# A change to a kernel

A Trainium2 kernel in Tile for eight cores. Each change is traced through the code before it is run; then its result is given, and at the end why.

## The inputs

From the reference program:

~~~python
D_MODEL = 2048
BATCH = 1
SEQ = 512
DEPTH = 1
CHUNK = 64
N_META = 16
FRONT_PAD = CHUNK - N_META
Q_BLOCK = 128
EPS = 1e-6
RET_WIDTH = D_MODEL // 2
RET_DV = 128
RET_HEADS = RET_WIDTH // RET_DV
RET_DK = 128
RET_QK = RET_HEADS * RET_DK
DIFF_WIDTH = D_MODEL // 2
DIFF_DH = 64
DIFF_DV = 2 * DIFF_DH
DIFF_HEADS = DIFF_WIDTH // DIFF_DV
DIFF_QK = DIFF_HEADS * 2 * DIFF_DH
MIX_WIDTH = RET_WIDTH + DIFF_WIDTH
IN_SIZES = [RET_QK, RET_QK, RET_WIDTH, RET_WIDTH, DIFF_QK, DIFF_QK, DIFF_WIDTH, DIFF_WIDTH]
IN_WIDTH = sum(IN_SIZES)
kernel_name = 'hymba_retention_diffattn_chunk_causal'
_drawn_inputs = setup_float32
def setup_float32(seed: int = 0) -> dict:
    key = jax.random.key(0)
    ks = jax.random.split(key, 13)
    f32 = jnp.float32
    return {
        'x': jax.random.normal(ks[0], (BATCH, SEQ, D_MODEL), f32),
        'meta_tokens': jax.random.normal(ks[1], (N_META, D_MODEL), f32),
        'norm_g': 1.0 + 0.01 * jax.random.normal(ks[2], (DEPTH, D_MODEL), f32),
        'w_in': jax.random.normal(ks[3], (DEPTH, D_MODEL, IN_WIDTH), f32) * D_MODEL ** -0.5,
        'w_out': jax.random.normal(ks[4], (DEPTH, MIX_WIDTH, D_MODEL), f32) * MIX_WIDTH ** -0.5,
        'ret_norm_g': 1.0 + 0.01 * jax.random.normal(ks[5], (DEPTH, RET_WIDTH), f32),
        'diff_norm_g': 1.0 + 0.01 * jax.random.normal(ks[6], (DEPTH, DIFF_WIDTH), f32),
        'lambda_q1': 0.1 * jax.random.normal(ks[7], (DEPTH, DIFF_DH), f32),
        'lambda_k1': 0.1 * jax.random.normal(ks[8], (DEPTH, DIFF_DH), f32),
        'lambda_q2': 0.1 * jax.random.normal(ks[9], (DEPTH, DIFF_DH), f32),
        'lambda_k2': 0.1 * jax.random.normal(ks[10], (DEPTH, DIFF_DH), f32),
        'final_norm_g': 1.0 + 0.01 * jax.random.normal(ks[11], (D_MODEL,), f32),
    }
def setup_float32(seed=0):
    import zlib
    import numpy as np
    out = dict(_drawn_inputs(seed))
    spreads = {}
    factors = {'norm_g': 5.747,
     'ret_norm_g': 55.812,
     'diff_norm_g': 64.0,
     'lambda_q1': 26.864,
     'lambda_k1': 41.952,
     'lambda_q2': 28.925,
     'lambda_k2': 43.862,
     'final_norm_g': 33.7}
    for name, (base, spread) in spreads.items():
        noise = np.random.default_rng([zlib.crc32(name.encode()), seed]).standard_normal(out[name].shape)
        drawn = base * np.exp(spread * noise) if base else spread * noise
        out[name] = __import__('jax').numpy.asarray(drawn.astype(out[name].dtype))
    for name, factor in factors.items():
        out[name] = (out[name] * factor).astype(out[name].dtype)
    return out
def setup_inputs():
    return {k: jnp.asarray(v).astype(jnp.bfloat16) for k, v in setup_float32(0).items()}
~~~

## The kernel

This version passes the check below.

~~~python
import numpy as np
import ml_dtypes
import concourse.bass as bass
from concourse import mybir
from concourse.libnrt import PhysicalAddress, logical_to_physical_core_id
from concourse.replica_groups import get_dma_mask_from_physical
BF = mybir.dt.bfloat16
U16 = mybir.dt.uint16
F32 = mybir.dt.float32
ACT = mybir.ActivationFunctionType
ALU = mybir.AluOpType
AX = mybir.AxisListType
D = 2048
KT = 16
NM = 16
PIECES = ((0, 2), (2, 4), (4, 8), (8, 12), (12, 14), (14, 16))
EPS = 1e-6
LAM_INIT = 0.8 - 0.6 * float(np.exp(-0.3 * 0))
NEG = -1e30
OCLIP = 2.0**66
OVER = 2.0**108
FSC = 2.0**-22
LMAX = 88.7
LAMCLIP = 2.0**115
def input_shard_spec():
    return {
        "x": (None, ("core_a", "core_b", "hbm"), None),
        "w_out": (None, None, ("core_a", "core_b", "hbm")),
        "ret_norm_g": (None, ("core_a", "core_b", "hbm")),
        "diff_norm_g": (None, ("core_a", "core_b", "hbm")),
        "final_norm_g": (("core_a", "core_b", "hbm"),),
    }
def _tables():
    bf = ml_dtypes.bfloat16
    p = np.arange(128)
    tab = np.zeros((8, 128, 1152), np.float32)
    lin = np.zeros((8, 2, 528), np.float32)
    pos = 48 + np.arange(528)
    for h in range(8):
        s8 = 2.0 ** (2 - h)
        t, s = p[:, None], p[None, :]
        c = np.where(s > t, -2.0 * s8 * (s - t), 0.0)
        c = np.where((t < 64) & (s >= 64), NEG, c)
        tab[h, :, :128] = c
        lg = np.log(np.float32(1.0 - 2.0 ** (-5.0 - h)))
        s, tt = p[:, None], np.arange(512)[None, :]
        dec = np.exp(lg * np.abs(tt - s)) * 128.0**-0.5
        dec = np.where((s >= 64) & (tt < 64), 0.0, dec)
        tab[h, :, 128:640] = dec
        tab[h, :NM, 640:] = np.exp(lg * ((64 + np.arange(512))[None, :] - (48 + np.arange(NM))[:, None])) * 128.0**-0.5
        lin[h, 0] = s8 * 64 * (pos // 64)
        lin[h, 1] = s8 * (pos % 64)
    return tab.astype(bf), lin.astype(bf)
def kernel(tc, ins, outs):
    nc = tc.nc
    out = outs[0]
    x, w_in, w_out = ins["x"], ins["w_in"], ins["w_out"]
    tab_np, lin_np = _tables()
    tab_d = nc.inline_tensor(tab_np, name="tab_const")
    lin_d = nc.inline_tensor(lin_np, name="lin_const")
    def after(inst, other, why):
        tc.add_manual_dep(inst.ins, other.ins.name, mybir.DependencyInfo(mybir.DependencyClass.Sync, mybir.DependencyReason.DATA), reason=why)
    with (
        tc.sbuf_pool(name="const", bufs=1) as cp,
        tc.sbuf_pool(name="work", bufs=3) as wk,
        tc.psum_pool(name="ptr", bufs=2) as ptr,
        tc.psum_pool(name="ppp", bufs=3) as ppp,
        tc.psum_pool(name="pat", bufs=3) as pat,
        tc.manual_schedule(),
    ):
        def psT(shape, nm, dt=BF):
            return ptr.tile(shape, dt, name=nm, tag="tr")
        def psP(shape, nm):
            return ppp.tile(shape, F32, name=nm, tag="pp")
        def psA(shape, nm):
            return pat.tile(shape, F32, name=nm, tag="at")
        xl = cp.tile([80, D], BF, name="xl")
        gv = cp.tile([16, 128], BF, name="gv")
        hgain = cp.tile([128, 2], BF, name="hgain")
        ws = {g: cp.tile([128, KT, 128], BF, name=f"w_{g}") for g in ("rq", "rk", "dq", "dk")}
        wv = cp.tile([128, KT, 256], BF, name="wv")
        wg = cp.tile([128, KT, 256], BF, name="wg")
        wo = cp.tile([128, KT, 256], BF, name="wo")
        tab = cp.tile([128, 1024], BF, name="tab")
        tabc = cp.tile([128, 128], BF, name="tabc")
        xa = cp.tile([64, 8, 256], BF, name="xa")
        xs = cp.tile([128, 4, 256], BF, name="xs")
        gfin = cp.tile([128, 256], BF, name="gfin")
        lqk = cp.tile([1, 4, 64], BF, name="lqk")
        qd0 = cp.tile([128, 512], BF, name="qd0")
        qd1 = cp.tile([128, 512], BF, name="qd1")
        kd0 = cp.tile([128, 528], BF, name="kd0")
        kd1 = cp.tile([128, 528], BF, name="kd1")
        xq = [cp.tile([128, k1 - k0, 528], BF, name=f"xq{q}") for q, (k0, k1) in enumerate(PIECES)]
        mineq = [cp.tile([128, k1 - k0, 64], BF, name=f"mineq{q}") for q, (k0, k1) in enumerate(PIECES)]
        rbc = cp.tile([128, 528], F32, name="rbc")
        rcol = cp.tile([128, 5], F32, name="rcol")
        rs2 = cp.tile([128, 1], F32, name="rs2")
        twin = cp.tile([64, 2, 64], F32, name="twin")
        dup = cp.tile([128, 64], BF, name="dup")
        rc8 = cp.tile([128, 8], F32, name="rc8")
        scl = cp.tile([128, 8, 2], F32, name="scl")
        rhl = cp.tile([128, 8], BF, name="rhl")
        dhl = cp.tile([128, 8, 64], BF, name="dhl")
        oneb = cp.tile([128, 128], BF, name="oneb")
        ev = [cp.tile([128, 8, 2, 128], BF, name=f"ev{i}") for i in range(4)]
        mine = [cp.tile([128, 2, 128], BF, name=f"mine{i}") for i in range(4)]
        fin = [cp.tile([128, 8, 260 if i == 3 else 258], U16, name=f"fin{i}") for i in range(4)]
        def wload(dst, sec, k0=0, k1=KT):
            src = w_in[0, k0 * 128:k1 * 128, bass.ds(pid * 128 + sec * 1024, 128)].rearrange("(k p) c -> p k c", p=128)
            return nc.sync.dma_start(out=dst, in_=src)
        nc.scalar.dma_start(out=xl[0:64, :], in_=x[0, :, :])
        nc.scalar.dma_start(out=gv[0:16, :], in_=ins["norm_g"][0, :].rearrange("(k p) -> k p", p=128))
        nc.scalar.dma_start(out=xl[64:80, :], in_=ins["meta_tokens"][:, :])
        idf = cp.tile([128, 128], F32, name="idf")
        idb = cp.tile([128, 128], BF, name="idb")
        onesf = cp.tile([128, 128], F32, name="onesf")
        mhalf = cp.tile([128, 2], F32, name="mhalf")
        vmT = cp.tile([128, 2, 128], BF, name="vmT")
        nc.gpsimd.memset(idf[:], 0.0)
        nc.gpsimd.affine_select(out=idf[:], in_=idf[:], compare_op=ALU.not_equal, fill=1.0, base=0, pattern=[[-1, 128]], channel_multiplier=1)
        groups = [list(range(8))]
        with tc.collective(replica_groups=groups, shared_outs=[t[:] for t in xq + ev + fin + [xa, rc8]], sems=14) as cc:
            here = pid = nc.partition_id()
            wload(ws["dq"][:, 0:8, :], 4, 0, 8)
            wload(ws["dk"][:, 0:4, :], 5, 0, 4)
            for j, nm in enumerate(("lambda_q1", "lambda_k1", "lambda_q2", "lambda_k2")):
                nc.sync.dma_start(out=lqk[:, j, :], in_=ins[nm][:, :])
            nc.scalar.preload_act_table(ACT.Exp)
            nc.vector.tensor_copy(out=idb[:], in_=idf[:])
            nc.vector.memset(mhalf[:], -0.5)
            nc.vector.memset(onesf[:], 1.0)
            nc.vector.memset(oneb[:], 1.0)
            nc.vector.tensor_copy(out=twin[:], in_=idf[0:64, 0:64].unsqueeze(1).to_broadcast([64, 2, 64]))
            nc.vector.tensor_tensor(out=dup[:], in0=idb[:, 0:64], in1=idb[:, 64:128], op=ALU.add)
            nc.vector.memset(kd1[0:64, :], 0.0)
            gT = cp.tile([128, 18], F32, name="gT")
            ssq = cp.tile([80, 1], F32, name="ssq")
            rs = cp.tile([80, 1], F32, name="rs")
            junk = cp.tile([80, D], BF, name="junk")
            nlam = cp.tile([128, 1], F32, name="nlam")
            dgx = cp.tile([80, 17], F32, name="dgx")
            acc = [psP([128, 512], "pj") for _ in range(3)] + [psA([128, 512], "pj")]
            def warm(n):
                for _ in range(n):
                    nc.tensor.matmul(acc[0][:, 0:128], lhsT=idb[:], rhs=idb[:], start=True, stop=True)
            warm(16)
            pg = psT([128, 16], "pg")
            nc.tensor.transpose(pg[:], gv[0:16, :], idb[0:16, 0:16])
            nc.vector.tensor_copy(out=gT[:, 0:16], in_=pg[:])
            nc.scalar.activation(out=junk[:], in_=xl[:], func=ACT.Square, accum_out=ssq[:])
            nc.vector.memset(dgx[:], 0.0)
            evq = []
            for q, (k0, k1) in enumerate(PIECES):
                n = k1 - k0
                if k0 % 4 == 0:
                    warm(6 * (k0 == 8))
                    pt = psT([128, 4, 64], "pt")
                    for k in range(k0, k0 + 4):
                        nc.tensor.transpose(pt[:, k - k0, :], xl[0:64, k * 128:(k + 1) * 128], idb[0:64, 0:64])
                o = k0 % 4
                gb = gT[:, k0:k1].unsqueeze(2).to_broadcast([128, n, 64])
                evq.append(nc.vector.tensor_tensor(out=mineq[q][:], in0=pt[:, o:o + n, :], in1=gb, op=ALU.mult))
            def send_x(q):
                inc = cc.remote_dma_broadcast_einops(xq[q][:, :, 16:528], mineq[q][:], remote_sem=cc.sems[q], repeat="R p k t -> S p k (R t)")
                cc.wait_inc(cc.sems[q], inc, acquire=[xq[q][:, :, 16:528]])
            for q in range(3):
                send_x(q)
            nc.vector.memset(qd1[0:64, :], 0.0)
            nc.vector.memset(qd1[0:2, :], 1.0)
            nc.gpsimd.tensor_scalar(out=rs[:], in0=ssq[:], scalar1=1.0 / D, scalar2=EPS, op0=ALU.mult, op1=ALU.add)
            nc.gpsimd.tensor_tensor(out=rs[:], in0=rs[:], in1=mhalf[0:80, 0:1], op=ALU.pow)
            diag = nc.vector.tensor_scalar(out=dgx[64:80, 0:16], in0=idf[64:80, 64:80], scalar1=rs[64:80, :], scalar2=None, op0=ALU.mult)
            nc.gpsimd.memset(rcol[:], 1.0)
            def meta():
                ptm = psT([128, 16, 16], "ptm")
                for k in range(KT):
                    nc.tensor.transpose(ptm[:, k, :], xl[64:80, k * 128:(k + 1) * 128], idb[64:80, 64:80])
                send_stats()
                send_x(3)
                for q, (k0, k1) in enumerate(PIECES):
                    gm = gT[:, k0:k1].unsqueeze(2).to_broadcast([128, k1 - k0, 16])
                    done = nc.vector.tensor_tensor(out=xq[q][:, :, 0:16], in0=ptm[:, k0:k1, :], in1=gm, op=ALU.mult)
                return done
            def lam():
                lneg = dgx[0:1, 16:17]
                lexp = cp.tile([1, 2], F32, name="lexp")
                lsum = cp.tile([1, 2], F32, name="lsum")
                ljunk = cp.tile([1, 64], F32, name="ljunk")
                for j in range(2):
                    nc.vector.scalar_tensor_tensor(out=ljunk[:], in0=lqk[:, 2 * j, :], scalar=1.0, in1=lqk[:, 2 * j + 1, :], op0=ALU.mult, op1=ALU.mult, accum_out=lsum[:, j:j + 1])
                nc.vector.tensor_scalar_min(out=lsum[:], in0=lsum[:], scalar1=LMAX)
                nc.scalar.activation(out=lexp[:], in_=lsum[:], func=ACT.Exp)
                nc.vector.scalar_tensor_tensor(out=lneg, in0=lexp[:, 1:2], scalar=-LAM_INIT, in1=lexp[:, 0:1], op0=ALU.add, op1=ALU.subtract)
                nc.vector.tensor_scalar(out=lneg, in0=lneg, scalar1=LAMCLIP, scalar2=-LAMCLIP, op0=ALU.min, op1=ALU.max)
            def spread():
                pr = psA([128, 17], "pr")
                nc.tensor.matmul(pr[:], lhsT=onesf[0:80, :], rhs=dgx[:], start=True, stop=True)
                done = nc.vector.tensor_copy(out=rbc[:, 0:16], in_=pr[:, 0:16])
                nc.vector.tensor_copy(out=nlam[:], in_=pr[:, 16:17])
                return done
            def send_stats():
                pr = psA([128, 1], "prs")
                nc.tensor.matmul(pr[:], lhsT=twin[:].rearrange("p a b -> p (a b)"), rhs=rs[0:64, :], start=True, stop=True)
                nc.vector.tensor_copy(out=rs2[:], in_=pr[:])
                inc = cc.remote_dma_broadcast_einops(rc8[:], rs2[:], remote_sem=cc.sems[6], repeat="R p o -> S p (R o)")
                cc.wait_inc(cc.sems[6], inc, acquire=[rc8[:]])
            def spread_x():
                nc.vector.tensor_copy(out=rhl[:], in_=rc8[:])
                nc.vector.tensor_tensor(out=rhl[64:128, :], in0=rc8[64:128, :], in1=rhl[64:128, :], op=ALU.subtract)
                nc.vector.tensor_tensor(out=dhl[:], in0=dup[:].unsqueeze(1).to_broadcast([128, 8, 64]), in1=rhl[:].unsqueeze(2).to_broadcast([128, 8, 64]), op=ALU.mult)
                pr = psA([128, 512], "prx")
                nc.tensor.matmul(pr[:], lhsT=oneb[:], rhs=dhl[:].rearrange("p r t -> p (r t)"), start=True, stop=True)
                nc.scalar.copy(out=rbc[:, 16:528], in_=pr[:])
                nc.vector.memset(qd0[64:128, :], 1.0)
                nc.vector.memset(scl[:], FSC * FSC)
            after(wload(ws["dk"][:, 4:8, :], 5, 4, 8), evq[2], "between the x quarters")
            wload(ws["dq"][:, 8:12, :], 4, 8, 12)
            rqT = cp.tile([128, 512], BF, name="rqT")
            rkT = cp.tile([128, 528], BF, name="rkT")
            def xcol(k, a, n):
                q = next(q for q, (k0, k1) in enumerate(PIECES) if k < k1)
                return xq[q][:, k - PIECES[q][0], a:a + n]
            QSPAN = ((16, 256), (272, 256))
            KSPAN = ((0, 272), (272, 256))
            def proj_T(ps, w, span, k0, k1):
                a, n = span
                for k in range(k0, k1):
                    mm = nc.tensor.matmul(ps[:, 0:n], lhsT=w[:, k, :], rhs=xcol(k, a, n), start=k == 0, stop=k == KT - 1)
                return mm
            def evac(dst, ps, p0, p1, span, c0):
                a, n = span
                nc.vector.tensor_tensor(out=dst[p0:p1, c0:c0 + n], in0=ps[p0:p1, 0:n], in1=rbc[p0:p1, a:a + n], op=ALU.mult)
            def evac2(dsts, ps, span, c0):
                a, n = span
                raw = cp.tile([128, n], F32, name=f"raw{c0}")
                nc.scalar.copy(out=raw[:], in_=ps[:, 0:n])
                for p0, dst in zip((0, 64), dsts):
                    nc.gpsimd.tensor_tensor(out=dst[p0:p0 + 64, c0:c0 + n], in0=raw[p0:p0 + 64, :], in1=rbc[p0:p0 + 64, a:a + n], op=ALU.mult)
            plan = [("dq", QSPAN[0]), ("dk", KSPAN[0]), ("dk", KSPAN[1]), ("dq", QSPAN[1])]
            for q, (k0, k1) in enumerate(PIECES):
                for p, m in {0: ((0, 0), (0, 3)), 1: ((1, 0), (1, 3), (0, 1), (0, 2), (1, 1), (1, 2))}.get(q, [(q, m) for m in ((0, 3, 1, 2) if q < 5 else (0, 3))]):
                    k0, k1 = PIECES[p]
                    if q == 3 and m == 1:
                        spread_x()
                    if q == 2 and m == 1:
                        sent = spread()
                        after(nc.gpsimd.memset(vmT[:], 0.0), sent, "behind the x exchange")
                        send_x(4)
                        after(wload(ws["dk"][:, 12:14, :], 5, 12, 14), sent, "behind the x exchange")
                        wload(ws["dq"][:, 14:16, :], 4, 14, 16)
                        wload(ws["dk"][:, 14:15, :], 5, 14, 15)
                    mm = proj_T(acc[m], ws[plan[m][0]], plan[m][1], k0, k1)
                    if q == 3 and m == 0:
                        after(nc.gpsimd.memset(vmT[:, :, 16:17], 0.0), mm, "behind the weights")
                        send_x(5)
                    if q == 3 and m == 3:
                        last = mm
                if q == 0:
                    cols = meta()
                    lam()
                    after(wload(ws["dk"][:, 8:12, :], 5, 8, 12), cols, "between the x quarters")
                    wload(ws["dq"][:, 12:14, :], 4, 12, 14)
                    nc.sync.dma_start(out=kd0[64:66, :], in_=lin_d[bass.ds(pid, 1), :, :].rearrange("o p f -> (o p) f"))
                    nc.sync.dma_start(out=kd1[0:2, :], in_=lin_d[bass.ds(pid, 1), :, :].rearrange("o p f -> (o p) f"))
            after(wload(ws["dk"][:, 15:16, :], 5, 15, 16), last, "behind the x exchange")
            for k in (14, 15):
                for m in (1, 2):
                    proj_T(acc[m], ws[plan[m][0]], plan[m][1], k, k + 1)
            wload(ws["rk"][:, 0:2, :], 1, 0, 2)
            wload(ws["rk"][:, 2:4, :], 1, 2, 4)
            wload(ws["rk"][:, 4:8, :], 1, 4, 8)
            nc.sync.dma_start(out=tabc[:], in_=tab_d[bass.ds(pid, 1), :, 0:128].rearrange("o p f -> (o p) f"))
            wload(ws["rk"][:, 8:12, :], 1, 8, 12)
            wload(ws["rk"][:, 12:16, :], 1, 12, 16)
            for k in (0, 8):
                wload(ws["rq"][:, k:k + 8, :], 0, k, k + 8)
            for k in (0, 8):
                wload(wv[:, k:k + 8, 0:128], 2, k, k + 8)
                wload(wv[:, k:k + 8, 128:256], 6, k, k + 8)
            nc.sync.dma_start(out=tab[:], in_=tab_d[bass.ds(pid, 1), :, 128:1152].rearrange("o p f -> (o p) f"))
            nc.sync.dma_start(out=hgain[:, 0:1], in_=ins["ret_norm_g"][0, :].rearrange("(p o) -> p o", o=1))
            nc.sync.dma_start(out=hgain[:, 1:2], in_=ins["diff_norm_g"][0, :].rearrange("(p o) -> p o", o=1))
            for h in range(2):
                nc.sync.dma_start(out=rcol[64 * h:64 * h + 64, 0:4], in_=rc8[0:64, h::2])
            nc.sync.dma_start(out=rcol[0:16, 4:5], in_=rs[64:80, :])
            wload(wg[:, :, 0:128], 3)
            wload(wg[:, :, 128:256], 7)
            nc.sync.dma_start(out=wo[:], in_=w_out[0].rearrange("(k p) c -> p k c", p=128))
            nc.sync.dma_start(out=gfin[:], in_=ins["final_norm_g"].rearrange("(o c) -> o c", o=1).to_broadcast([128, 256]))
            AT = {}
            ST = {}
            def scores(i, comps, pools):
                nk = 16 + 128 * (i + 1)
                pieces = [(0, nk)] if nk <= 512 else [(0, 272), (272, nk)]
                if 0 in comps:
                    ST[i] = (wk.tile([128, 2, 2], F32, name="l", tag="l", bufs=4), {}, len(pieces))
                l, P, npc = ST[i]
                ps, mx, bias = {}, {}, {}
                for c in comps:
                    q, k, kp = (qd0, kd0, 66) if c == 0 else (qd1, kd1, 128)
                    for j, (a, b) in enumerate(pieces):
                        ps[c, j] = pools.pop(0)([128, 512], "sc")
                        nc.tensor.matmul(ps[c, j][:, 0:b - a], lhsT=q[0:kp, 128 * i:128 * i + 128], rhs=k[0:kp, a:b], start=True, stop=True)
                for c in comps:
                    a, b = pieces[-1]
                    diag = ps[c, npc - 1][:, b - a - 128:b - a]
                    nc.vector.tensor_tensor(out=diag, in0=diag, in1=tabc[:], op=ALU.add)
                for c in comps:
                    mx[c] = wk.tile([128, 2], F32, name="mx", tag="mx", bufs=4)
                    for j, (a, b) in enumerate(pieces):
                        nc.vector.tensor_reduce(out=mx[c][:, j:j + 1], in_=ps[c, j][:, 0:b - a], axis=AX.X, op=ALU.max)
                for c in comps:
                    bias[c] = wk.tile([128, 1], F32, name="bias", tag="bias", bufs=4)
                    if npc == 2:
                        nc.vector.tensor_scalar(out=bias[c][:], in0=mx[c][:, 0:1], scalar1=mx[c][:, 1:2], scalar2=-0.125, op0=ALU.max, op1=ALU.mult)
                    else:
                        nc.vector.tensor_scalar(out=bias[c][:], in0=mx[c][:, 0:1], scalar1=-0.125, scalar2=None, op0=ALU.mult)
                for c in comps:
                    P[c] = wk.tile([128, 528], BF, name=f"P{c}", tag=f"P{c}", bufs=3)
                    for j, (a, b) in enumerate(pieces):
                        nc.scalar.activation(out=P[c][:, a:b], in_=ps[c, j][:, 0:b - a], func=ACT.Exp, scale=0.125, bias=bias[c][:], accum_out=l[:, c, j:j + 1])
            CW = {}
            def weights(i):
                l, P, npc = ST[i]
                nk = 16 + 128 * (i + 1)
                r = wk.tile([128, 2], F32, name="r", tag="r", bufs=4)
                if npc == 2:
                    nc.vector.tensor_tensor(out=r[:], in0=l[:, :, 0], in1=l[:, :, 1], op=ALU.add)
                    nc.vector.reciprocal(out=r[:], in_=r[:])
                else:
                    nc.vector.reciprocal(out=r[:], in_=l[:, :, 0])
                t1 = wk.tile([128, 528], F32, name="t1", tag="t1", bufs=2)
                t0 = wk.tile([128, 528], F32, name="t0", tag="t0", bufs=2)
                cw = wk.tile([128, 528], BF, name="cw", tag="cw", bufs=3)
                nc.gpsimd.tensor_scalar(out=t1[:, 0:nk], in0=P[1][:, 0:nk], scalar1=r[:, 1:2], scalar2=nlam[:], op0=ALU.mult, op1=ALU.mult)
                nc.gpsimd.tensor_scalar(out=t0[:, 0:nk], in0=P[0][:, 0:nk], scalar1=r[:, 0:1], scalar2=None, op0=ALU.mult)
                nc.gpsimd.tensor_tensor(out=cw[:, 0:nk], in0=t0[:, 0:nk], in1=t1[:, 0:nk], op=ALU.add)
                CW[i] = cw
            def combine(i):
                at = cp.tile([128, 128 * (i + 2)], BF, name=f"at{i}")
                blocks = [0] + [16 + 128 * j for j in range(i + 1)]
                pt = psT([128, 128 * (i + 2)], "pat")
                for m, a in enumerate(blocks):
                    nc.tensor.transpose(pt[:, 128 * m:128 * m + 128], CW[i][:, a:a + 128], idb[:])
                nc.scalar.copy(out=at[:], in_=pt[:])
                AT[i] = at
            pk = [psT([128, 512], "pk", F32) for _ in range(2)]
            for k in (0, 2):
                for i in range(2):
                    proj_T(pk[i], ws["rk"], KSPAN[i], k, k + 2)
            evac(qd0, acc[0], 0, 64, QSPAN[0], 0)
            evac(kd0, acc[1], 0, 64, KSPAN[0], 0)
            evac(qd1, acc[0], 64, 128, QSPAN[0], 0)
            evac(kd1, acc[1], 64, 128, KSPAN[0], 0)
            evac2((qd0, qd1), acc[3], QSPAN[1], 256)
            evac2((kd0, kd1), acc[2], KSPAN[1], 272)
            scores(0, (0, 1), [psA, psA])
            proj_T(pk[0], ws["rk"], KSPAN[0], 4, 8)
            proj_T(pk[1], ws["rk"], KSPAN[1], 4, 8)
            scores(1, (0, 1), [psP, psP])
            proj_T(pk[0], ws["rk"], KSPAN[0], 8, 16)
            nc.scalar.copy(out=rkT[:, 0:272], in_=pk[0][:, 0:272])
            weights(0)
            scores(2, (0, 1), [psA, psA])
            proj_T(pk[1], ws["rk"], KSPAN[1], 8, 16)
            weights(1)
            nc.scalar.copy(out=rkT[:, 272:528], in_=pk[1][:, 0:256])
            pq = [psP([128, 512], "pq")]
            proj_T(pq[0], ws["rq"], QSPAN[0], 0, 8)
            scores(3, (0,), [psA, psP])
            weights(2)
            combine(0)
            proj_T(pq[0], ws["rq"], QSPAN[0], 8, 16)
            scores(3, (1,), [psA, psA])
            evac(rqT, pq[0], 0, 128, QSPAN[0], 0)
            pq.append(psP([128, 512], "pq"))
            proj_T(pq[1], ws["rq"], QSPAN[1], 0, 8)
            weights(3)
            combine(1)
            proj_T(pq[1], ws["rq"], QSPAN[1], 8, 16)
            evac(rqT, pq[1], 0, 128, QSPAN[1], 256)
            V = {}
            vm = cp.tile([128, 256], BF, name="vm")
            AR = {}
            PV = {}
            arm = cp.tile([128, 512], BF, name="arm")
            def values(i, k0=0, k1=KT):
                if k0 == 0:
                    PV[i] = psP([128, 512], "pv")
                for k in range(k0, k1):
                    nc.tensor.matmul(PV[i][:, 0:256], lhsT=xcol(k, 16 + 128 * i, 128), rhs=wv[:, k, :], start=k == 0, stop=k == KT - 1)
                if k1 == KT:
                    v = cp.tile([128, 256], BF, name=f"v{i}")
                    nc.scalar.activation(out=v[:], in_=PV[i][:, 0:256], func=ACT.Copy, scale=rcol[:, i:i + 1])
                    V[i] = v
            def ret_scores(j):
                n = 512 - 128 * j
                ps = psA([128, 512], "rsc")
                nc.tensor.matmul(ps[:, 0:n], lhsT=rkT[:, 16 + 128 * j:144 + 128 * j], rhs=rqT[:, 128 * j:512], start=True, stop=True)
                ar = cp.tile([128, n], BF, name=f"ar{j}")
                nc.vector.scalar_tensor_tensor(out=ar[:], in0=ps[:, 0:n], scalar=rcol[:, j:j + 1], in1=tab[:, 0:n], op0=ALU.mult, op1=ALU.mult)
                AR[j] = ar
            values(0, 0, 8)
            ret_scores(0)
            values(0, 8, 16)
            combine(2)
            ret_scores(1)
            psm = psP([128, 2, 16], "pvm")
            for h in range(2):
                for k in range(KT):
                    nc.tensor.matmul(psm[:, h, :], lhsT=wv[:, k, 128 * h:128 * h + 128], rhs=xcol(k, 0, 16), start=k == 0, stop=k == KT - 1)
            nc.vector.tensor_tensor(out=vmT[:, :, 0:16], in0=psm[:], in1=rbc[:, 0:16].unsqueeze(1).to_broadcast([128, 2, 16]), op=ALU.mult)
            ps = psA([128, 512], "rscm")
            nc.tensor.matmul(ps[:], lhsT=rkT[:, 0:128], rhs=rqT[:], start=True, stop=True)
            nc.vector.scalar_tensor_tensor(out=arm[:], in0=ps[:], scalar=rcol[:, 4:5], in1=tab[:, 512:1024], op0=ALU.mult, op1=ALU.mult)
            nc.vector.tensor_scalar(out=gT[:, 16:17], in0=hgain[:, 0:1], scalar1=0.5, scalar2=None, op0=ALU.mult)
            nc.vector.tensor_scalar(out=gT[:, 17:18], in0=hgain[:, 1:2], scalar1=0.5 * (1.0 - LAM_INIT), scalar2=None, op0=ALU.mult)
            values(1, 0, 8)
            pt = psT([128, 2, 128], "pvt")
            for h in range(2):
                nc.tensor.transpose(pt[:, h, :], vmT[:, h, :], idb[:])
            nc.scalar.copy(out=vm[:], in_=pt[:].rearrange("p h e -> p (h e)"))
            ret_scores(2)
            ret_scores(3)
            values(1, 8, 16)
            onT = [cp.tile([128, 2, 128], BF, name=f"onT{i}") for i in range(4)]
            ON = {}
            def attend(i):
                at = AT[i]
                po = psA([128, 256], "po")
                nc.tensor.matmul(po[:, 128:256], lhsT=at[:, 0:128], rhs=vm[:, 128:256], start=True, stop=False)
                for j in range(i + 1):
                    nc.tensor.matmul(po[:, 128:256], lhsT=at[:, 128 * (j + 1):128 * (j + 2)], rhs=V[j][:, 128:256], start=False, stop=j == i)
                nc.tensor.matmul(po[:, 0:128], lhsT=arm[:, 128 * i:128 * i + 128], rhs=vm[:, 0:128], start=True, stop=False)
                for j in range(i + 1):
                    nc.tensor.matmul(po[:, 0:128], lhsT=AR[j][:, 128 * (i - j):128 * (i - j) + 128], rhs=V[j][:, 0:128], start=False, stop=j == i)
                st = wk.tile([128, 6], F32, name="st", tag="st", bufs=4)
                mv = wk.tile([128, 3], F32, name="mv", tag="mv", bufs=4)
                sc = wk.tile([128, 2], F32, name="sc2", tag="sc2", bufs=4)
                jk = wk.tile([128, 128], F32, name="jk", tag="jk", bufs=2)
                dss = wk.tile([128, 1], F32, name="dss", tag="dss", bufs=4)
                od = wk.tile([128, 128], F32, name="od", tag="od", bufs=2)
                on = wk.tile([128, 256], BF, name="on", tag="on", bufs=2)
                nc.vector.tensor_scalar(out=od[:], in0=po[:, 128:256], scalar1=OCLIP, scalar2=-OCLIP, op0=ALU.min, op1=ALU.max)
                nc.scalar.activation(out=jk[:], in_=od[:], func=ACT.Square, scale=2.0**-10, accum_out=dss[:])
                nc.vector.bn_stats(out=st[:], in_=po[:, 0:128])
                nc.vector.bn_aggr(out=mv[:, 0:2], in_=st[:])
                nc.vector.tensor_scalar(out=mv[:, 2:3], in0=dss[:], scalar1=OVER, scalar2=2.0**13, op0=ALU.min, op1=ALU.mult)
                nc.vector.tensor_scalar(out=sc[:], in0=mv[:, 1:3], scalar1=EPS, scalar2=None, op0=ALU.add)
                nc.gpsimd.tensor_tensor(out=sc[:], in0=sc[:], in1=mhalf[:], op=ALU.pow)
                nc.vector.scalar_tensor_tensor(out=sc[:, 1:2], in0=dss[:], scalar=OVER, in1=sc[:, 1:2], op0=ALU.is_lt, op1=ALU.mult)
                nc.vector.tensor_scalar(out=on[:, 128:256], in0=od[:], scalar1=sc[:, 1:2], scalar2=None, op0=ALU.mult)
                nc.vector.tensor_scalar(out=on[:, 0:128], in0=po[:, 0:128], scalar1=mv[:, 0:1], scalar2=sc[:, 0:1], op0=ALU.subtract, op1=ALU.mult)
                ON[i] = on
            def turn(i):
                pt = psT([128, 2, 128], "pon")
                for h in range(2):
                    nc.tensor.transpose(pt[:, h, :], ON[i][:, 128 * h:128 * h + 128], idb[:])
                for h in range(2):
                    nc.scalar.activation(out=onT[i][:, h, :], in_=pt[:, h, :], func=ACT.Copy, scale=gT[:, 16 + h:17 + h])
            PG = {}
            def gate_mm(i, h):
                if h == 0:
                    PG[i] = psP([128, 2, 128], "pgate")
                for k in range(KT):
                    nc.tensor.matmul(PG[i][:, h, :], lhsT=wg[:, k, 128 * h:128 * h + 128], rhs=xcol(k, 16 + 128 * i, 128), start=k == 0, stop=k == KT - 1)
            def gate_mix(i):
                a = 16 + 128 * i
                z = wk.tile([128, 2, 128], BF, name="z", tag="z", bufs=2)
                th = wk.tile([128, 2, 128], BF, name="th", tag="th", bufs=2)
                zo = wk.tile([128, 2, 128], BF, name="zo", tag="zo", bufs=2)
                nc.vector.tensor_tensor(out=z[:], in0=PG[i][:], in1=rbc[:, a:a + 128].unsqueeze(1).to_broadcast([128, 2, 128]), op=ALU.mult)
                nc.scalar.activation(out=th[:], in_=z[:], func=ACT.Tanh, scale=0.5)
                nc.vector.tensor_tensor(out=zo[:], in0=z[:], in1=onT[i][:], op=ALU.mult)
                nc.vector.scalar_tensor_tensor(out=mine[i][:], in0=th[:], scalar=1.0, in1=zo[:], op0=ALU.add, op1=ALU.mult)
                j = min(i, 2)
                EVS.setdefault(j, []).append(cc.remote_dma_broadcast_einops(ev[i][:].rearrange("p r h t -> p r (h t)"), mine[i][:].rearrange("p h t -> p (h t)"), remote_sem=cc.sems[7 + j], repeat="R p f -> S p R f"))
                if i != 2:
                    cc.wait_inc(cc.sems[7 + j], sum(EVS[j]), acquire=[[ev[0][:], xa[:]], [ev[1][:]], None, [ev[2][:], ev[3][:]]][i])
                if i == 0:
                    for h in range(2):
                        nc.sync.dma_start(out=xs[64 * h:64 * h + 64, :, :], in_=xa[:, h::2, :])
            PY = {}
            COLS = (((0, 256),), ((0, 208), (208, 48)))
            def outproj(i, h=0):
                c0, w = COLS[i == 3][h]
                py = psP([128, 256], "py")
                if i == 3:
                    nc.tensor.matmul(py[:, 0:w], lhsT=idb[:], rhs=xs[:, i, c0:c0 + w], start=True, stop=False)
                for k in range(KT):
                    nc.tensor.matmul(py[:, 0:w], lhsT=ev[i][:, k % 8, k // 8, :], rhs=wo[:, k, c0:c0 + w], start=i < 3 and k == 0, stop=k == KT - 1)
                y = py
                if i < 3:
                    y = wk.tile([128, 256], F32, name="y", tag="y", bufs=2)
                    nc.vector.tensor_tensor(out=y[:], in0=py[:, 0:256], in1=xs[:, i, :], op=ALU.add)
                PY[i, h] = y
                if i == 3 and h == 0:
                    gain(i)
                if h == 0:
                    hj = wk.tile([128, 256], BF, name="hj", tag="hj", bufs=2)
                    nc.scalar.activation(out=hj[:, 0:w], in_=y[:, 0:w], func=ACT.Square, scale=D**-0.5, accum_out=fin[i][:, 0, 256:258].bitcast(F32))
            def gain(i, h=0):
                c0, w = COLS[i == 3][h]
                y = PY[i, h]
                if h == 1:
                    yc = wk.tile([128, 48], F32, name="yc", tag="yc", bufs=1)
                    hj = wk.tile([128, 48], F32, name="hk", tag="hk", bufs=1)
                    nc.vector.tensor_copy(out=yc[:], in_=y[:, 0:w])
                nc.vector.tensor_tensor(out=fin[i][:, 0, c0:c0 + w].bitcast(BF), in0=y[:, 0:w], in1=gfin[:, c0:c0 + w], op=ALU.mult)
                if h == 1:
                    nc.vector.scalar_tensor_tensor(out=hj[:], in0=yc[:], scalar=1.0 / D, in1=yc[:], op0=ALU.mult, op1=ALU.mult, accum_out=fin[i][:, 0, 258:260].bitcast(F32))
            def gather(tiles):
                for arm in tc.SwitchCoreId([mybir.EngineType.Pool], n=128):
                    me = arm.logical % 8
                    if me == 0:
                        continue
                    to = logical_to_physical_core_id(arm.logical - me, 0, trn_type="TRN2")
                    pa = PhysicalAddress.from_phys(to)
                    for i in tiles:
                        cc.remote_dma(fin[i][:, me, :], fin[i][:, 0, :], remote_sem=cc.sems[10 + i], pid=pa.pnc, routing_id=pa.rid, dma_engine_mask=get_dma_mask_from_physical(arm.pa.phys, to))
            FS = {}
            def factor(i):
                cc.wait_inc(cc.sems[10 + i], 80, acquire=[fin[i][:, 1:, :]])
                fs = wk.tile([128, 1], F32, name="fs", tag="fs", bufs=4)
                nh = 2 if i == 3 else 1
                sq = wk.tile([128, 8, nh], F32, name="sq", tag="sq", bufs=2)
                nc.vector.scalar_tensor_tensor(out=sq[:], in0=fin[i][:, :, 256:].bitcast(F32), scalar=EPS / (8 * nh), in1=scl[:, :, 0:nh], op0=ALU.add, op1=ALU.mult, accum_out=fs[:])
                if i == 0:
                    nc.gpsimd.tensor_tensor(out=fs[:], in0=fs[:], in1=mhalf[:, 0:1], op=ALU.pow)
                else:
                    nc.vector.reciprocal(out=fs[:], in_=fs[:])
                    nc.scalar.activation(out=fs[:], in_=fs[:], func=ACT.Sqrt)
                FS[i] = fs
            def store(i, a, b, eng, issue=nc.sync):
                ot = wk.tile([128, 8, 256], BF, name="ot", tag="ot", bufs=10)
                src, dst = fin[i][:, a:b, 0:256].bitcast(BF), ot[:, 0:b - a, :]
                if eng is nc.scalar:
                    nc.scalar.activation(out=dst, in_=src, func=ACT.Copy, scale=FS[i][:])
                else:
                    nc.vector.tensor_scalar(out=dst, in0=src, scalar1=FS[i][:], scalar2=None, op0=ALU.mult)
                rows = out[0, 128 * i:128 * i + 128, :].rearrange("p (r f) -> p r f", r=8)
                issue.dma_start(out=rows[:, a:b, :], in_=dst)
            OT = {}
            attend(0)
            EVS = {0: [cc.remote_dma_broadcast_einops(xa[:], xl[0:64, :].rearrange("p (s f) -> p s f", s=8), remote_sem=cc.sems[7], rearrange="R p S f -> S p R f")]}
            values(2)
            combine(3)
            attend(1)
            values(3)
            turn(0)
            attend(2)
            gate_mm(0, 0)
            turn(1)
            attend(3)
            gate_mm(0, 1)
            gate_mix(0)
            turn(2)
            gate_mm(1, 0)
            gate_mm(1, 1)
            gate_mix(1)
            gate_mm(2, 0)
            turn(3)
            gate_mm(2, 1)
            gate_mix(2)
            gate_mm(3, 0)
            gate_mm(3, 1)
            gate_mix(3)
            nc.vector.tensor_scalar(out=gfin[:], in0=gfin[:], scalar1=FSC, scalar2=None, op0=ALU.mult)
            nc.scalar.preload_act_table(ACT.Sqrt)
            outproj(0)
            gain(0)
            outproj(1)
            gain(1)
            gather((0, 1))
            with tc.If(here == 0):
                factor(0)
            outproj(2)
            with tc.If(here == 0):
                store(0, 0, 8, nc.vector)
            gain(2)
            with tc.If(here == 0):
                factor(1)
                store(1, 0, 4, nc.vector)
                store(1, 4, 8, nc.scalar)
            outproj(3, 0)
            outproj(3, 1)
            gain(3, 1)
            gather((2, 3))
            with tc.If(here == 0):
                factor(2)
                store(2, 0, 4, nc.vector)
                store(2, 4, 8, nc.vector)
                factor(3)
                store(3, 0, 2, nc.vector)
                store(3, 6, 8, nc.scalar, nc.scalar)
                store(3, 2, 6, nc.vector)
~~~

## The check

Each version is built for the chip and then run in the instruction-level simulator with its race detector on. The run must end, and the outputs must be finite and agree with the reference within bounds. A version can fail by a data race, a semaphore race, a deadlock, NaN or inf, wrong values, a read of memory that it has not written, or a refusal by the build. The simulator fills memory that was never written with NaN and refuses most reads of bytes that still belong to an earlier tile. Tile gives a tile its slot at its first write; tiles of one tag take their slots in the order in which the code first writes them, while other ready work may be reordered; a deadlock over slots is found when the kernel is built.

## Change 1, to the kernel above

~~~diff
--- before.py
+++ after.py
@@ -120,7 +120,7 @@
         nc.gpsimd.memset(idf[:], 0.0)
         nc.gpsimd.affine_select(out=idf[:], in_=idf[:], compare_op=ALU.not_equal, fill=1.0, base=0, pattern=[[-1, 128]], channel_multiplier=1)
         groups = [list(range(8))]
-        with tc.collective(replica_groups=groups, shared_outs=[t[:] for t in xq + ev + fin + [xa, rc8]], sems=14) as cc:
+        with tc.collective(replica_groups=groups, shared_outs=[t[:] for t in xq + ev + fin + [xa, rc8]], sems=13) as cc:
             here = pid = nc.partition_id()
             wload(ws["dq"][:, 0:8, :], 4, 0, 8)
             wload(ws["dk"][:, 0:4, :], 5, 0, 4)
@@ -474,11 +474,11 @@
                 nc.scalar.activation(out=th[:], in_=z[:], func=ACT.Tanh, scale=0.5)
                 nc.vector.tensor_tensor(out=zo[:], in0=z[:], in1=onT[i][:], op=ALU.mult)
                 nc.vector.scalar_tensor_tensor(out=mine[i][:], in0=th[:], scalar=1.0, in1=zo[:], op0=ALU.add, op1=ALU.mult)
-                j = min(i, 2)
-                EVS.setdefault(j, []).append(cc.remote_dma_broadcast_einops(ev[i][:].rearrange("p r h t -> p r (h t)"), mine[i][:].rearrange("p h t -> p (h t)"), remote_sem=cc.sems[7 + j], repeat="R p f -> S p R f"))
-                if i != 2:
-                    cc.wait_inc(cc.sems[7 + j], sum(EVS[j]), acquire=[[ev[0][:], xa[:]], [ev[1][:]], None, [ev[2][:], ev[3][:]]][i])
-                if i == 0:
+                j = max(i, 1)
+                EVS.setdefault(j, []).append(cc.remote_dma_broadcast_einops(ev[i][:].rearrange("p r h t -> p r (h t)"), mine[i][:].rearrange("p h t -> p (h t)"), remote_sem=cc.sems[6 + j], repeat="R p f -> S p R f"))
+                if i > 0:
+                    cc.wait_inc(cc.sems[6 + j], sum(EVS[j]), acquire=[ev[0][:], ev[1][:], xa[:]] if i == 1 else [ev[i][:]])
+                if i == 1:
                     for h in range(2):
                         nc.sync.dma_start(out=xs[64 * h:64 * h + 64, :, :], in_=xa[:, h::2, :])
             PY = {}
@@ -518,10 +518,10 @@
                     to = logical_to_physical_core_id(arm.logical - me, 0, trn_type="TRN2")
                     pa = PhysicalAddress.from_phys(to)
                     for i in tiles:
-                        cc.remote_dma(fin[i][:, me, :], fin[i][:, 0, :], remote_sem=cc.sems[10 + i], pid=pa.pnc, routing_id=pa.rid, dma_engine_mask=get_dma_mask_from_physical(arm.pa.phys, to))
+                        cc.remote_dma(fin[i][:, me, :], fin[i][:, 0, :], remote_sem=cc.sems[9 + i], pid=pa.pnc, routing_id=pa.rid, dma_engine_mask=get_dma_mask_from_physical(arm.pa.phys, to))
             FS = {}
             def factor(i):
-                cc.wait_inc(cc.sems[10 + i], 80, acquire=[fin[i][:, 1:, :]])
+                cc.wait_inc(cc.sems[9 + i], 80, acquire=[fin[i][:, 1:, :]])
                 fs = wk.tile([128, 1], F32, name="fs", tag="fs", bufs=4)
                 nh = 2 if i == 3 else 1
                 sq = wk.tile([128, 8, nh], F32, name="sq", tag="sq", bufs=2)
@@ -543,7 +543,7 @@
                 issue.dma_start(out=rows[:, a:b, :], in_=dst)
             OT = {}
             attend(0)
-            EVS = {0: [cc.remote_dma_broadcast_einops(xa[:], xl[0:64, :].rearrange("p (s f) -> p s f", s=8), remote_sem=cc.sems[7], rearrange="R p S f -> S p R f")]}
+            EVS = {1: [cc.remote_dma_broadcast_einops(xa[:], xl[0:64, :].rearrange("p (s f) -> p s f", s=8), remote_sem=cc.sems[7], rearrange="R p S f -> S p R f")]}
             values(2)
             combine(3)
             attend(1)
~~~

### Trace

1. The hunks, in order.
 - `sems=14` becomes `sems=13`: the legal indices are now `cc.sems[0]` to `cc.sems[12]`.
 - `gate_mix`: `j = max(i, 1)`, semaphore `6 + j`, a wait when `i > 0`, new acquire lists, and the `xa` to `xs` copy moved from i = 0 to i = 1. It touches `ev`, `mine`, `xa`, `xs` and the semaphores of the exchange.
 - `gather` and `factor`: the semaphore index goes from `10 + i` to `9 + i`; the buffers are `fin[i]`.
 - `EVS = {1: [...]}`: the key changes from 0 to 1; the `xa` broadcast stays on `cc.sems[7]`.
 No tile, pool tag, bank or shape changes.

2. Index range. The x pieces use `cc.sems[q]` with q = 0 to 5, and the statistics use `cc.sems[6]`. In `gate_mix`, i = 0 gives j = 1 and index 7; i = 1 gives j = 1 and index 7; i = 2 gives index 8; i = 3 gives index 9. In `gather`, `9 + i` gives 9, 10, 11, 12 for i = 0 to 3. The highest is 12, inside 13, so no index runs out of range.

3. Overlap of users. By index: 7 holds xa, ev0 and ev1; 8 holds ev2; 9 holds ev3 from `gate_mix(3)` and also fin0 from `gather((0, 1))`; 10, 11 and 12 hold fin1, fin2 and fin3. The old table had 7 for xa and ev0, 8 for ev1, 9 for ev2 and ev3, and 10 to 13 for fin. There, no exchange shared an index with fin. Index 9 is new as a shared one, between two streams that have separate waits. Its order is taken up in steps 6 to 8.

4. `EVS` keys. `EVS = {1: [...]}` is run after `attend(0)` and before `gate_mix(0)`. At i = 0, `setdefault(1, [])` finds the list and appends ev0. At i = 1, ev1 is appended, so `sum(EVS[1])` covers three broadcasts. At i = 2 and i = 3 a fresh one-element list is made, so each sum covers one broadcast. The wait on index 7 requires the full sum of all that was sent on it, with no other increment on that index. A partial mix of xa, ev0 and ev1 cannot meet a full sum, and the acquire list `[ev[0][:], ev[1][:], xa[:]]` names all three. This part closes.

5. The moved `xs` copy. It reads `xa` after the i = 1 wait, which acquires `xa[:]`. The first reader of `xs` is `outproj(0)` through `in1=xs[:, i, :]`, called after `gate_mix(3)`. The copy is written before that read, and Tile orders a local DMA write against a local read. `outproj(0)` reads `ev[0]`, acquired at i = 1, also earlier. `outproj(2)` reads `ev[2]`, acquired by `[ev[i][:]]` at i = 2, and `ev[3]` likewise at i = 3. No read has lost its acquire.

6. Index 9 on core 0. Its increments there come from two sources. Each core runs `gate_mix(3)`, whose broadcast uses `remote_sem=cc.sems[6 + j]` with j = 3. Each of cores 1 to 7 runs `gather((0, 1))`, whose first trip is `cc.remote_dma(fin[0][:, me, :], fin[0][:, 0, :], remote_sem=cc.sems[9 + i]` with i = 0. Core 0 waits twice: `cc.wait_inc(cc.sems[6 + j], sum(EVS[j]), acquire=... [ev[i][:]])` for ev3, then `cc.wait_inc(cc.sems[9 + i], 80, acquire=[fin[i][:, 1:, :]])` in `factor(0)`. The 80 for seven senders is unchanged; it depends on the engine count of each `dma_engine_mask`, which is not printed, and is not altered by an index shift. On cores 1 to 7 no fin increments arrive, so index 9 has only ev3 there.

7. Question: can a fin0 increment reach core 0 before all ev3 increments have? Take core 5 as the sender of fin0. Its `fin[0][:, 0, :]` is written by `gain(0)` and by the square's `accum_out` in `outproj(0)`. These need `ev[0]`, `wo`, `xs` and `gfin`, and nothing of `ev[3]`. Even if core 5 has passed its own ev3 wait first in program order, that wait counts landings in core 5's own SBUF. Core 3's ev3 may have landed in core 5 while its copy for core 0 is still on the way. No line makes core 5 wait for core 0 to have passed its ev3 wait; there is no message back from core 0 between `gate_mix(3)` and `gather((0, 1))`.

8. Could the DMA queues provide the order? The two transfers come from different cores in the general case. The Trainium skill, on DMA bandwidth and descriptors, says that nothing orders DMAs across the 16 engines, and that two DMAs in flight sharing a semaphore let a wait pass on the later one's early completions, with stale data as the measured result. That is this case, spread over cores. The strongly ordered increment covers only writes from its own SDMA engine, so it does not join core 5's fin0 to core 3's ev3.

9. A concrete bad count. Let the ev3 wait need E. Suppose core 3's ev3 part for core 0 is late, so the count is below E by that part. Fin0 increments from cores 5 and 6 arrive and lift the count to E. The wait passes, and `outproj(3)` may read `ev[3]` with core 3's block missing. In the other direction, late ev3 increments may then help meet the 80 in `factor(0)` while a fin0 row is still missing. The total of both streams still equals E plus 80, so the counts do not force a hang.

10. Does time make it harmless? Between the two on a sender lie 16 matmuls of `outproj(0)`, then `outproj(1)`, then the gather. That is a likely delay but not an ordering, and a detector that follows order rather than time sees two unordered sources meeting one wait. Where `wait_inc` is placed on an engine is not printed; by step 7 its place does not matter.

11. The remaining fin indices. 10, 11 and 12 each have one stream (fin1, fin2, fin3) and one wait of 80 on core 0. Index 8 has ev2 alone. These close.

12. Weighing. Range, keys, acquires and the `xs` move hold. The single fault is index 9, shared by the ev3 broadcast and the fin0 gather, with separate waits on core 0 and no order between them. The expected outcome is a semaphore race report at core 0's ev3 wait or at its fin0 wait. Wrong values or stale reads of `ev[3]` are only possible on some schedules, and a hang is not indicated by the totals. The forecast is a semaphore race.

Verdict before the run: it fails with a semaphore race (chance of passing: 4 in 100).

### Result

The version failed with a semaphore race.

~~~text
concourse.bass_interp.WorkerRaceCondition: Worker process crashed during simulation: 1 (exit code 1)
Worker 1 raised bass_rust.SemaphoreRace: PE (I-4173) waits for semaphore $110 collective_9_88 >= 16, which can be met by core 0 (I-1087) (incremented it to 2), core 6 (I-1087) (incremented it to 4), core 5 (I-1087) (incremented it to 6), core 4 (I-1087) (incremented it to 8), core 7 (I-1087) (incremented it to 10), core 2 (I-1087) (incremented it to 12), core 1 (I-1087) (incremented it to 14), core 2 (I-1146) (incremented it to 30) and also by core 1 (I-1144) (incremented it to 62): on hardware the wait may pass after either.
~~~

## Trying a fix

Steps 6 to 9 found this: PE's wait for 16 on `collective_9_88` is the ev3 wait; seven cores supply 14, and fin0 from core 2 (to 30) or core 1 (to 62) passes it without core 3. Fin0 needs an index whose wait precedes ev0: `cc.sems[6]`, with all 13 kept.

~~~diff
--- before.py
+++ after.py
@@ -519,8 +519,8 @@
                     pa = PhysicalAddress.from_phys(to)
                     for i in tiles:
-                        cc.remote_dma(fin[i][:, me, :], fin[i][:, 0, :], remote_sem=cc.sems[9 + i], pid=pa.pnc, routing_id=pa.rid, dma_engine_mask=get_dma_mask_from_physical(arm.pa.phys, to))
+                        cc.remote_dma(fin[i][:, me, :], fin[i][:, 0, :], remote_sem=cc.sems[9 + i if i else 6], pid=pa.pnc, routing_id=pa.rid, dma_engine_mask=get_dma_mask_from_physical(arm.pa.phys, to))
             FS = {}
             def factor(i):
-                cc.wait_inc(cc.sems[9 + i], 80, acquire=[fin[i][:, 1:, :]])
+                cc.wait_inc(cc.sems[9 + i if i else 6], 80, acquire=[fin[i][:, 1:, :]])
                 fs = wk.tile([128, 1], F32, name="fs", tag="fs", bufs=4)
                 nh = 2 if i == 3 else 1
~~~

Core 0's readers of `rc8`, `spread_x` and the `rcol` copies, feed `mine[0]`. Each sender needs core 0's ev0 before `outproj(0)` and its fin0, so fin0 follows the wait for 16; the next waits for 96. Index 9 keeps ev3 alone. The new risk is the padding of index 6 on cores 1 to 7 at the join, which should also follow their statistics waits. A pass is likely. Chance of passing: 85 in 100.

The patched version passed the check.

The pass confirms that `fin[0]` on index 6 races with no wait there; it was not run on a chip. The patch cures the fault and gives up no part of the change, though the safety of index 6 now rests on `rc8`'s readers feeding something that core 0 sends and that each sender waits for before its `fin[0]`, here `mine[0]`. The padding at the join raised no report.

## Why change 1 failed

The deciding rule is the message's: a wait must not be met by different sets of increments, with nothing ordering the remote ones before or after it; the Trainium skill's DMA page gives the reason. Before the change, fin sat on 10 to 13, away from every exchange.

On a chip this would be harmful too: nothing orders core 3's `ev[3]` before the PE read, so stale data is possible (not run).

The trace in hindsight. Steps 6 and 7 decided it: index 9 takes `ev[3]` and `fin[0]`, and no line orders one core's `fin[0]` behind another's `ev[3]`. Step 9's first count is of the kind that the message shows.

Step 9 is false in "late ev3 increments may then help meet the 80 in `factor(0)` while a fin0 row is still missing": the two announcements add to 16 + 80 = 96, equal to everything sent on index 9, so that dependent needs all of it.

Step 6 goes too far in "index 9 has only ev3 there" for cores 1 to 7: no fin increments arrive there, but the wait announced in the core 0 arm makes the join pad the other cores' count on that index. The reported race is on core 0 and does not turn on this.

The result settles step 12's choice between two waits: the `ev[3]` one is reported, and the `fin[0]` one, which needs all 96, cannot be met early. Step 6 left the `dma_engine_mask` counts open, correctly, since they are not printed. The patched version keeps `sems=13`, the moved `xs` copy and the merged index 7, which supports steps 2, 4 and 5.

To carry over. When semaphore indices are renumbered to save one, list every sender and wait per index over all loop values, and check that two streams sharing an index are either covered by one wait for their full sum, as on index 7 here, or have something ordering the later stream's increments behind the receiving core's wait for the earlier, as on index 6 in the patched version, or behind the increments that this wait counts.
